# A change to a kernel

A Trainium2 kernel in raw Bass. Each change is traced through the code before it is run; then its result is given, and at the end why.

## The inputs

From the reference program:

~~~python
D_MODEL = 1024
BATCH = 1
SEQ = 1024
DEPTH = 1
DEC_BATCH = 1
DEC_SEQ = 64
PAST_LEN = 1024
CHUNK = 64
Q_BLOCK = 128
H_A = 8
DH_A = 64
H_B = 4
DH_B = 64
DV_B = 2 * DH_B
W_A = H_A * DH_A
W_B = H_B * DV_B
D_FF = 2816
CONV_W = 3
EPS = 1e-6
LAYER_IDX = 1
LAMBDA_INIT = 0.8 - 0.6 * math.exp(-0.3 * (LAYER_IDX - 1))
ALIBI_SLOPES = np.array([2.0 ** (-8.0 * (i + 1) / H_B) for i in range(H_B)], dtype=np.float32)
SPLIT_POINTS = [W_A, 2 * W_A, 3 * W_A, 3 * W_A + H_A,
                3 * W_A + H_A + W_B, 3 * W_A + H_A + 2 * W_B, 3 * W_A + H_A + 3 * W_B,
                3 * W_A + H_A + 3 * W_B + D_MODEL]
N_IN = 3 * W_A + H_A + 3 * W_B + 2 * D_MODEL
kernel_name = 'hybrid_fox_diff_convffn_stream_step'
_drawn_inputs = setup_inputs
def setup_inputs(seed: int = 0) -> dict:
    key = jax.random.key(seed)
    keys = jax.random.split(key, 28)
    def n(i, shape, scale):
        return scale * jax.random.normal(keys[i], shape, jnp.float32)
    return {
        'x_prompt': n(0, (BATCH, SEQ, D_MODEL), 1.0),
        'x_sample': n(1, (DEC_BATCH, DEC_SEQ, D_MODEL), 1.0),
        'cache_a_k': n(2, (DEC_BATCH, PAST_LEN, H_A, DH_A), 1.0),
        'cache_a_v': n(3, (DEC_BATCH, PAST_LEN, H_A, DH_A), 1.0),
        'cache_a_logf': jax.nn.log_sigmoid(2.0 + n(4, (DEC_BATCH, PAST_LEN, H_A), 1.0)),
        'cache_b_k': n(5, (DEC_BATCH, PAST_LEN, H_B, 2, DH_B), 1.0),
        'cache_b_v': n(6, (DEC_BATCH, PAST_LEN, H_B, DV_B), 1.0),
        'state_ffn_conv': n(7, (DEC_BATCH, CONV_W - 1, 2 * D_FF), 1.0),
        'g_attn': 1.0 + n(8, (D_MODEL,), 0.1),
        'w_in': n(9, (D_MODEL, N_IN), D_MODEL ** -0.5),
        'b_f': 2.0 + n(10, (H_A,), 0.5),
        'qn_a': 1.0 + n(11, (DH_A,), 0.1),
        'kn_a': 1.0 + n(12, (DH_A,), 0.1),
        'qn_b': 1.0 + n(13, (DH_B,), 0.1),
        'kn_b': 1.0 + n(14, (DH_B,), 0.1),
        'lambda_q1': n(15, (DH_B,), 0.1),
        'lambda_k1': n(16, (DH_B,), 0.1),
        'lambda_q2': n(17, (DH_B,), 0.1),
        'lambda_k2': n(18, (DH_B,), 0.1),
        'subln_b': 1.0 + n(19, (DV_B,), 0.1),
        'w_oa': n(20, (W_A, D_MODEL), W_A ** -0.5),
        'w_ob': n(21, (W_B, D_MODEL), W_B ** -0.5),
        'w_out': n(22, (D_MODEL, D_MODEL), D_MODEL ** -0.5),
        'g_ffn': 1.0 + n(23, (D_MODEL,), 0.1),
        'w_up': n(24, (D_MODEL, 2 * D_FF), D_MODEL ** -0.5),
        'conv_w': n(25, (CONV_W, 2 * D_FF), CONV_W ** -0.5),
        'conv_b': n(26, (2 * D_FF,), 0.01),
        'w_down': n(27, (D_FF, D_MODEL), D_FF ** -0.5),
    }
def setup_inputs(seed=0):
    import zlib
    import numpy as np
    out = dict(_drawn_inputs(seed))
    spreads = {}
    factors = {'cache_a_logf': 4.407, 'qn_a': 3.28, 'lambda_k2': 4.028, 'conv_b': 8.0}
    for name, (base, spread) in spreads.items():
        noise = np.random.default_rng([zlib.crc32(name.encode()), seed]).standard_normal(out[name].shape)
        drawn = base * np.exp(spread * noise) if base else spread * noise
        out[name] = __import__('jax').numpy.asarray(drawn.astype(out[name].dtype))
    for name, factor in factors.items():
        out[name] = (out[name] * factor).astype(out[name].dtype)
    return out
~~~

## The kernel

This version passes the check below. Parts that the changes do not touch are left out, as marked.

~~~python
import math
from contextlib import ExitStack
import numpy as np
import concourse.bass as bass
from concourse import mybir
F32 = mybir.dt.float32
F32R = mybir.dt.float32r
I32 = mybir.dt.int32
ALU = mybir.AluOpType
ACT = mybir.ActivationFunctionType
AX = mybir.AxisListType.X
P = 128
D = 1024
T_P = 1024
T_S = 64
T = T_P + T_S
PAST = 1024
KB = D // P
DH = 64
H_A = 8
W_A = 512
W_B = 512
D_FF = 2816
FB = D_FF // P
EPS = 1e-6
LAMBDA_INIT = 0.8 - 0.6 * math.exp(-0.3 * (1 - 1))
BIG = 2.0 ** 100
NT = 9
CHUNKS = [(0, 364), (364, 364), (728, 360)]
# ... lines 30 to 33 left out
UNITS = 8
TILES = [7, 8, 6, 5, 4, 3, 2, 1, 0]
# ... lines 36 to 43 stand in the diff
    if kind == "A":
        gaps = {-1: [["Q0"], ["Q1"]], 7: [["Q2"], ["SS0", "K0"]], 8: [["K1"], ["K2"]], 6: [["SS1", "V0"], ["V1"]],
# ... lines 46 to 83 left out
        after = TILES[n + 1] if n + 1 < NT else None
# ... lines 85 to 110 left out
    job, s, grp = {}, {}, {}
    for it in plan:
# ... lines 113 to 121 left out
def build(nc, ins, outs):
# ... lines 123 to 143 left out
    ident = sb("ident", [P, P])
    vecs = sb("vecs", [P, 6 * 44 + 16])
# ... lines 146 to 148 left out
    gain_attn, gain_ffn = vecs[:, 264:272], vecs[:, 272:280]
    small = sb("small", [P, 48])
    eps_t = small[:, 0:1]
    gq_a, gk_a, gq_b, gk_b = (small[:, i:i + 1] for i in range(1, 5))
    sub_g = small[:, 5:6]
    neg_lam = small[:, 6:7]
# ... lines 155 to 166 left out
    banks = [pb(f"bank{i}", [P, 512]) for i in range(2)]
    psS = pb("psS", [P, 3 * 512])
    psT = pb("psT", [P, 2 * 512])
    psO = pb("psO", [P, 512])
    TGROUPS = [range(0, 3), range(3, 6), range(6, 9)]
    ring_u = [banks[0], banks[1], psS[:, 0:512], psS[:, 512:1024], psS[:, 1024:1536], psO]
    ring_d = [banks[0], banks[1], psO]
    three = [psS[:, 512 * c:512 * c + CHUNKS[c][1]] for c in range(3)]
# ... lines 175 to 180 left out
    dist = sb_n("dist", [P, T])
    half_ones = sb_n("half_ones", [P, P])
# ... lines 183 to 185 left out
    xT = sb1("xT", [P, KB, T])
    sq1 = [sb1(f"sq1_{i}", [P, T]) for i in range(2)]
    rstd1 = sb1("rstd1", [P, T])
    rows = sb1("rows", [44, 8, P])
    all_ones = sb1("all_ones", [P, P])
    dist_i = sb1("dist_i", [P, T], I32)
    lamv = sb1("lamv", [P, 4, DH])
    lamt = sb1("lamt", [P, 2 * DH + 4])
    maskf = sb1("maskf", [P, P])
    clog_tm = sb1("clog_tm", [P, 8, H_A])
    clog = sb1("clog", [H_A, PAST])
# ... lines 197 to 230 left out
    wraw3 = [sb3(f"wraw3_{s}", [P, KB, P]) for s in range(2)]
    wsp3 = [[sb3(f"w3_{'hl'[h]}{s}", [P, KB, P], F32R) for h in range(2)] for s in range(2)]
# ... lines 233 to 241 left out
    os_ = [sb3o(f"o_{'hl'[h]}", [P, KB, T], F32R) for h in range(2)]
    gates = [sb3o(f"gate{i}", [P, T]) for i in range(2)]
    mt = [[sb3o(f"m_{'ab'[g]}{x}", [P, 364]) for g in range(2)] for x in range(2)]
    s3o.close()
# ... lines 246 to 261 stand in the diff
    edges = sb5("edges", [P, 4, 2 * FB])
    edge_rows = sb5("edge_rows", [4 * FB, 2, P])
    ct = [sb5(f"ct{i}", [P, TU - 2]) for i in range(2)]
# ... lines 265 to 268 left out
    names = ("ld_vec ld_x ld_xs ld_small ld_clog lf_out c_out x_out "
             "idt cst dst msk vecT vecD xT_f xT_e sq_d ms_f sqrt1 rstd_d xh_s xl_s xh_d pool1 "
             "fz_e fchain lf_d csum_d clT_f clT_e lfT_f lfT_e lam_v lam_a small_d vpad "
             "wraw_s wh_d wl_d pj_f pj_d kcl_d s_f s_d p_d rd_d cb_d t_f th_d tl_d av_f o_d om_d "
# ... lines 273 to 279 stand in the diff
            return
        e.wait_ge(S[name], value)
# ... lines 282 to 291 left out
    J1 = {n: i + 1 for i, n in enumerate(JOBS1)}
# ... lines 293 to 313 left out
    def _(sp):
# ... lines 315 to 354 left out
        base, f0 = 8, 0
        up = w_up.rearrange("(k p) (h j c) -> j h p k c", p=P, c=P, h=2)
        dn = w_down.rearrange("(k p) (i s c) -> i s p k c", p=P, c=P, s=2)
        for ng in GROUPS:
# ... lines 359 to 370 left out
    def _(pool):
        pool.memset(ident[:], 0.0).then_inc(S["idt"], 1)
        pool.wait_ge(S["idt"], 1)
        pool.affine_select(out=ident[:], in_=ident[:], compare_op=ALU.not_equal, fill=1.0, base=0,
# ... lines 375 to 380 stand in the diff
        for i, g in ((6, g_attn), (7, g_ffn)):
            pool.dma_start(rows[0:KB, i, :], g.rearrange("(b c) -> b c", c=P)).then_inc(S["ld_vec"], 16)
# ... lines 383 to 387 left out
        pool.dma_start(bf_t, b_f.rearrange("(p a) -> p a", a=1)).then_inc(S["ld_small"], 16)
# ... lines 389 to 404 stand in the diff
        pool.wait_ge(S["fchain"], 1)
        pool.memset(fones[:], 1.0).then_inc(S["pool1"], 1)
        pool.wait_ge(S["csum_d"], 3)
        pool.dma_start(c_scr[0, :, 0:T_P], csum[:, 0, 0:T_P]).then_inc(S["c_out"], 16)
# ... lines 409 to 467 left out
        for fb in range(KB):
# ... lines 469 to 475 left out
        for fb in range(KB):
# ... lines 477 to 493 left out
    def _(pe):
        def mm(out, w, x, first, last, **kw):
            return pe.matmul(out, w, x, start=first, stop=last, **kw)
        def split_product(out, ws, xs, kblocks, tok, lo=0, hi=None):
            steps = [(k, ab) for k in kblocks for ab in PASSES]
            for i in range(lo, len(steps) if hi is None else hi):
                k, (a, b) = steps[i]
# ... lines 501 to 516 stand in the diff
            pe.wait_ge(S["sq_d"], k + 1)
            if k == 0:
                pe.wait_ge(S["cst"], 1)
            for c, (c0, n) in enumerate(CHUNKS):
# ... lines 521 to 529 stand in the diff
                    if t < 8:
                        r = pe.transpose(out[:, P * (t - t0):P * (t - t0) + P], x_tm[:, t, P * k:P * k + P], ident[:])
                    else:
                        r = pe.transpose(out, x_tm[0:T_S, 8, P * k:P * k + P], ident[0:T_S, 0:T_S])
# ... lines 534 to 540 stand in the diff
            c0, m = CHUNKS[c]
            return split_product(bank[:, 0:m], wsp[slot], xn, range(KB), slice(c0, c0 + m), lo, hi)
        def transposed(bank, src, tiles, tail_rows=T_S):
# ... lines 544 to 547 left out
        def job(name, n, idx, base_of, U=None, lo=0, hi=None):
# ... lines 549 to 573 left out
            elif kind in ("NQ", "NK"):
                if name == "NQ0":
                    pe.wait_ge(S["rt_d"], 1 if U is None else U.u + 2)
                pe.sem_inc(S["hold_pe"], 1)
                for j, t in enumerate(TGROUPS[c]):
                    m = T_S if t == 8 else P
                    for h in range(2):
                        src = root[0:m, t, "QK".index(kind[1]), h:h + 1].broadcast_to([m, DH])
# ... lines 582 to 592 left out
            elif kind == "OT":
# ... lines 594 to 597 left out
                for j, t in enumerate(TGROUPS[c]):
                    r = pe.transpose(bank[:, P * j:P * j + P], o_tm[:, t, :], ident[:])
            r.then_inc(S["pj_f"], 1)
# ... lines 601 to 610 stand in the diff
                        n = T_S if t == 8 else P
                        r = pe.transpose(psO[0:n, 8 * t:8 * t + 8], logf[:, P * t:P * t + n], ident[0:H_A, 0:H_A])
                    r.then_inc(S["lfT_f"], 1)
        def body(U):
            u = U.u
            begun = None
            for it in U.plan:
# ... lines 618 to 648 left out
                elif it[0] == "T":
# ... lines 650 to 656 left out
                    src = sc[m]
# ... lines 658 to 664 left out
                elif it[0] == "AV":
# ... lines 666 to 677 left out
                    for x, (src, kb, tb, nk) in enumerate(parts):
                        last = x == len(parts) - 1
                        mm(psO[:, 0:2 * w], pt[0][0:nk, tb, :], src[0:nk, kb, :, vc], x == 0, False)
# ... lines 681 to 700 stand in the diff
        pe.wait_ge(S["m_l"], 3 * KB)
        pe.wait_ge(S["on4"], 1)
# ... lines 703 to 709 stand in the diff
            for c, (c0, m) in enumerate(CHUNKS):
                j = 3 * fb + c
                wait(pe, "x1_d", j - 1)
                split_product(banks[j % 2][:, 0:m], wsp3[fb % 2], ms, range(KB), slice(c0, c0 + m)).then_inc(S["wo_f"], 1)
# ... lines 714 to 751 stand in the diff
                            x = 3 * s + part
                            pe.wait_ge(S["yT_free"], i * 6 + (x + 1))
                            if part == 0:
                                pe.wait_ge(S["dn_free"], i * 6 + (24 * gi + 3 * s + 6))
                            for j, t in enumerate(TGROUPS[part]):
# ... lines 757 to 762 stand in the diff
        def copy(out, in_, **kw):
            return act.activation(out, in_, ACT.Copy, **kw)
        act.wait_ge(S["idt"], 2)
        copy(ident_r[:], ident[:]).then_inc(S["idr"], 1)
        act.wait_ge(S["msk"], 2)
# ... lines 768 to 779 stand in the diff
                act.wait_ge(S[used_sem], used)
            return value
        for k in range(KB):
# ... lines 783 to 788 stand in the diff
            act.activation(rstd1[:, c0:c0 + n], three[c], ACT.Sqrt, bias=eps_t).then_inc(S["sqrt1"], 1)
# ... lines 790 to 795 left out
        for k in range(KB):
            act.wait_ge(S["xh_d"], k + 1)
# ... lines 798 to 803 stand in the diff
            u = 0 if U is None else U.u + 1
            act.wait_ge(S["pj_f"], n)
            if kind in ("F", "Q", "K", "V", "G0", "G1"):
                c0, m = CHUNKS[c]
                src, tok = bank[:, 0:m], slice(c0, c0 + m)
# ... lines 809 to 836 left out
            elif kind in ("VT", "KT"):
                dst = v_tm if kind == "VT" else k_tm
# ... lines 839 to 890 left out
        for it in PROLOGUE_PLAN:
            if isinstance(it, str):
                evacuate(it, J1[it], J1[it], lambda name: J1[name])
                if it == "V2":
                    act.wait_ge(S["lfT_f"], 1)
# ... lines 896 to 901 stand in the diff
                act.activation(fa[:], fa[:], ACT.Exp, scale=-1.0).then_inc(S["fz_e"], 1)
                act.wait_ge(S["fz_e"], 2)
                act.activation(fa[:], fa[:], ACT.Ln, bias=one_t[0:H_A]).then_inc(S["fz_e"], 1)
# ... lines 905 to 993 left out
        for fb in range(KB):
            act.wait_ge(S["x1_d"], 3 * fb + 3)
# ... lines 996 to 1010 stand in the diff
        for gi, ng in enumerate(GROUPS):
            if gi:
                act.wait_ge(S["dn_f"], 24 * gi)
            with act.Fori(0, ng) as i:
# ... lines 1015 to 1041 stand in the diff
            pair += ng
            f0 += ng
            final = gi == len(GROUPS) - 1
# ... lines 1045 to 1048 left out
            def down(i):
                for s in range(2):
                    if not (final and isinstance(i, int) and i == 3):
                        act.wait_ge(S[f"w3_s{s}"], i * 16 + (64 + 16 * (pair + 2)))
                        act.wait_ge(S["dn_f"], i * 6 + (24 * gi + 3 * s + 3))
                        copy(wsp3[s][0][:], wraw3[s][:]).then_inc(S["w3h"], 1)
                    if final:
                        wait(act, f"y_o{s}", i * 32)
                        for part in range(3):
                            act.wait_ge(S["yT_f"], i * 6 + (3 * s + part + 1))
                            bank = (psT[:, 0:512], psT[:, 512:1024], psS[:, 0:512])[part]
                            whole = 3 if part < 2 else 2
                            r = copy(y_tm[s][:, 3 * part:3 * part + whole, :],
                                     bank[:, 0:whole * P].rearrange("p (t c) -> p t c", c=P))
                            if part == 2:
                                r = copy(y_tm[s][0:T_S, 8, :], bank[0:T_S, 2 * P:3 * P])
                            r.then_inc(S["yT_free"], 1)
# ... lines 1066 to 1075 left out
    def _(dve):
        chain = [0]
        def link(ins, name="fchain"):
            chain[0] += 1
            ins.then_inc(S["dchain"], 1)
            dve.wait_ge(S["dchain"], chain[0])
        def high_of(t):
            return t.bitcast(F32)
        def rest(out, in_, high):
# ... lines 1085 to 1090 stand in the diff
        dve.tensor_scalar(sub_g, sub_g, 1.0 - LAMBDA_INIT, None, ALU.mult).then_inc(S["small_d"], 1)
        dve.tensor_tensor(lamt[:, 0:DH], lamv[:, 0, :], lamv[:, 1, :], ALU.mult).then_inc(S["lam_v"], 1)
        dve.tensor_tensor(lamt[:, DH:2 * DH], lamv[:, 2, :], lamv[:, 3, :], ALU.mult).then_inc(S["lam_v"], 1)
# ... lines 1094 to 1108 stand in the diff
            dve.wait_ge(S["wh_d"], number)
            rest(wsp[slot][1][:], wraw[:], wsp[slot][0][:]).then_inc(S["wl_d"], 1)
# ... lines 1111 to 1150 left out
        for it in PROLOGUE_PLAN:
            if isinstance(it, str):
# ... lines 1153 to 1158 stand in the diff
                dve.tensor_tensor(logf[:], fz[:], fa[:], ALU.subtract).then_inc(S["lf_d"], 1)
                dve.wait_ge(S["lf_d"], 1)
# ... lines 1161 to 1290 left out
        for fb in range(KB):
            for c, (c0, m) in enumerate(CHUNKS):
                j = 3 * fb + c
                dve.wait_ge(S["wo_f"], j + 1)
                if c == 0:
                    dve.wait_ge(S[f"ld_xi{fb % 2}"], 16 * (fb // 2 + 1))
# ... lines 1297 to 1327 stand in the diff
                                             ALU.mult, ALU.add).then_inc(S["c1_d"], 1)
                    gap = TU - 2 - T_P
                    dve.tensor_copy(edges[:, :, b].rearrange("p (a r) -> p a r", r=2),
                                    ub[h][:, T_P:T_P + 2 * gap].rearrange("p (a r) -> p a r", r=gap)[:, :, 0:2]
                                    ).then_inc(S["edge_d"], 1)
# ... lines 1333 to 1346 stand in the diff
            def down(i):
                for s in range(2):
                    for c, (c0, m) in enumerate(CHUNKS):
                        x = 3 * s + c
                        dve.wait_ge(S["dn_f"], i * 6 + (24 * gi + x + 1))
                        now = x1[:, i * 2 + s, c0:c0 + m]
                        out = y_blk[s][:, c0:c0 + m] if final else now
                        dve.tensor_tensor(out, ring_d[x % 3][:, 0:m], now, ALU.add).then_inc(S["dn_free"], 1)
                    if not (final and isinstance(i, int)):
                        dve.wait_ge(S["w3h"], i * 2 + (blk + 3 + s))
                        rest(wsp3[s][1][:], wraw3[s][:], wsp3[s][0][:]).then_inc(S["w3l"], 1)
# ... lines 1358 to 1373 left out
def kernel(**inputs):
# ... lines 1375 to 1380 left out
    for name in _INS:
        a = _np.ascontiguousarray(inputs[name])
        arrays[f"in_{name}"] = a
        ins.append(nc.dram_tensor(f"in_{name}", a.shape, _mybir.dt.from_np(a.dtype), kind="ExternalInput").ap())
# ... lines 1385 to 1389 left out
~~~

## The check

Each version is built for the chip and then run in the instruction-level simulator with its race detector on. The run must end, and the outputs must be finite and agree with the reference within bounds. A version can fail by a data race, a semaphore race, a deadlock, NaN or inf, wrong values, a read of memory that it has not written, or a refusal by the build. The simulator fills memory that was never written with NaN and refuses most reads of bytes that still belong to an earlier tile.

## Change 1, to the kernel above

~~~diff
--- before.py
+++ after.py
@@ -36,8 +36,8 @@
 GROUPS = [6, 6, 5, 5]
 PASSES = [(0, 0), (0, 1), (1, 0)]
 PROLOGUE_PLAN = [("W", "F"), ("W", "Q"), "F0", "F1", "F2", ("FORGET",), ("W", "K"), "Q0", "Q1", "Q2", ("W", "V"),
-                 "K0", "K1", "K2", "SS0", "SS1", ("NORM",), "V0", "V1", "V2", "NQ0", "NQ1", "NQ2", "NK0", "NK1", "NK2",
-                 ("SCALE",), "VT0", "VT1", "VT2", "KT0", "KT1", "KT2", ("SPLIT",), "KC0", "KC1", ("WFIRST",)]
+                 "K0", "K1", "K2", "SS0", "SS1", ("NORM",), "V0", "NQ0", "NQ1", "NQ2", "NK0", "NK1", "NK2", ("SCALE",),
+                 "V1", "KT0", "KT1", "KT2", "V2", "VT0", "VT1", "VT2", ("SPLIT",), "KC0", "KC1", ("WFIRST",)]
 PROLOGUE_JOBS = [x for x in PROLOGUE_PLAN if isinstance(x, str)]
 PROLOGUE_BLOCKS = {"F": (1, 1), "Q": (2, 0), "K": (3, 1), "V": (4, 0)}
 def unit_plan(kind, nxt):
@@ -246,16 +246,18 @@
     s4 = ExitStack()
     sb4, _ = alloc(s4)
     x1 = sb4("x1", [P, KB, T])
+    rstd4 = sb4("rstd4", [P, T])
     ones4 = sb4("ones4", [P, P])
     x_in = [sb4(f"x_in{i}", [P, T]) for i in range(2)]
     sq4 = [sb4(f"sq4_{i}", [P, T]) for i in range(2)]
-    rstd4 = sb4("rstd4", [P, T])
+    sums_out = [psT[:, 0:CHUNKS[0][1]], psT[:, 512:512 + CHUNKS[1][1]], psO[:, 0:CHUNKS[2][1]]]
     s4.close()
     s3m.close()
     s5 = ExitStack()
     sb5, _ = alloc(s5)
     x2s = [sb5(f"x2_{'hl'[h]}", [P, KB, T], F32R) for h in range(2)]
     sb5("x1_stays", [P, KB, T])
+    sb5("rstd4_stays", [P, T])
     gsp = [sb5(f"g_{'hl'[h]}", [P, max(GROUPS), T], F32R) for h in range(2)]
     TU = T + 4
     ub = [sb5(f"u{i}", [P, NT * P + 8]) for i in range(2)]
@@ -273,7 +275,7 @@
              "rs_d of_d sq_rt rt_d norm_d sph_d spl_d vch_d vcl_d dch st_v st_k st_g0 st_g1 st_o ld_vc ld_kc ld_cum "
              "w3_s0 w3_s1 w3h w3l ld_o0 ld_o1 oh_d ol_d mg_f mg_d ld_g gmul m_h m_l ld_xi0 ld_xi1 wo_f x1_d sq4_d "
              "ms4_f sqrt4 r4_d t4_s x2h x2l on4 up_f up_free u_free edge_d edge_o edgeT_f edgeT_e ct_a c1_d silu_d gm_d gh_d gl_free dn_f dn_free "
-             "dst_a dst_m idr ms_pad hold_pe yT_f yT_free y_o0 y_o1 pads hold_dve hold_pool dchain").split()
+             "dst_a dst_m idr ms_pad hold_pe state_d yT_f yT_free y_o0 y_o1 pads hold_dve hold_pool dchain").split()
     S = {n: sem(n) for n in names}
     def wait(e, name, value):
         if isinstance(value, int) and value <= 0:
@@ -375,6 +377,16 @@
                            pattern=[[-1, P]], channel_multiplier=1).then_inc(S["idt"], 1)
         pool.memset(all_ones[:], 1.0 / D).then_inc(S["cst"], 1)
         pool.memset(eps_t, EPS).then_inc(S["cst"], 1)
+        pool.iota(dist_i[:], pattern=[[-1, T]], base=T - P, channel_multiplier=1).then_inc(S["dst"], 1)
+        pool.memset(half_ones[:], 0.0).then_inc(S["cst"], 1)
+        pool.wait_ge(S["cst"], 3)
+        pool.memset(half_ones[0:DH, 0:DH], 1.0 / DH).then_inc(S["cst"], 1)
+        pool.memset(half_ones[DH:P, DH:P], 1.0 / DH).then_inc(S["cst"], 1)
+        pool.wait_ge(S["cst"], 5)
+        pool.memset(maskf[:], 0.0).then_inc(S["msk"], 1)
+        pool.wait_ge(S["msk"], 1)
+        pool.affine_select(out=maskf[:], in_=maskf[:], compare_op=ALU.is_ge, fill=BIG, base=0,
+                           pattern=[[-1, P]], channel_multiplier=1).then_inc(S["msk"], 1)
         for i in range(6):
             src = [conv_w[0], conv_w[1], conv_w[2], conv_b, st_conv[0, 0], st_conv[0, 1]][i]
             pool.dma_start(rows[:, i, :], src.rearrange("(b c) -> b c", c=P)).then_inc(S["ld_vec"], 16)
@@ -389,16 +401,6 @@
         for i, l in enumerate((l_q1, l_k1, l_q2, l_k2)):
             pool.dma_start(lamv[:, i, :], l.rearrange("(a d) -> a d", a=1).broadcast_to([P, DH])).then_inc(S["ld_small"], 16)
         pool.dma_start(clog_tm[:], c_alogf.rearrange("o (t p) h -> (o p) t h", p=P)).then_inc(S["ld_clog"], 16)
-        pool.iota(dist_i[:], pattern=[[-1, T]], base=T - P, channel_multiplier=1).then_inc(S["dst"], 1)
-        pool.memset(half_ones[:], 0.0).then_inc(S["cst"], 1)
-        pool.wait_ge(S["cst"], 3)
-        pool.memset(half_ones[0:DH, 0:DH], 1.0 / DH).then_inc(S["cst"], 1)
-        pool.memset(half_ones[DH:P, DH:P], 1.0 / DH).then_inc(S["cst"], 1)
-        pool.wait_ge(S["cst"], 5)
-        pool.memset(maskf[:], 0.0).then_inc(S["msk"], 1)
-        pool.wait_ge(S["msk"], 1)
-        pool.affine_select(out=maskf[:], in_=maskf[:], compare_op=ALU.is_ge, fill=BIG, base=0,
-                           pattern=[[-1, P]], channel_multiplier=1).then_inc(S["msk"], 1)
         for k in range(KB):
             pool.wait_ge(S["xT_e"], 3 * k + 3)
             pool.dma_start(x_scr[k], xT[:, k, :]).then_inc(S["x_out"], 16)
@@ -501,16 +503,6 @@
                 r = mm(out, ws[a][:, k, :], xs[b][:, k, tok], i == 0, i == len(steps) - 1)
             return r
         pe.wait_ge(S["idt"], 2)
-        pe.wait_ge(S["ld_vec"], 16 * 8)
-        for i in range(6):
-            pe.transpose(psO[:, 44 * i:44 * i + 44], rows[0:44, i, :], ident[0:44, 0:44])
-        for i in (6, 7):
-            r = pe.transpose(psO[:, 264 + 8 * (i - 6):272 + 8 * (i - 6)], rows[0:KB, i, :], ident[0:KB, 0:KB])
-        r.then_inc(S["vecT"], 1)
-        pe.wait_ge(S["ld_clog"], 16)
-        for t in range(8):
-            r = pe.transpose(psT[0:H_A, P * t:P * t + P], clog_tm[:, t, :], ident[:])
-        r.then_inc(S["clT_f"], 1)
         pe.wait_ge(S["ld_x"], 16)
         pe.wait_ge(S["ld_xs"], 16)
         def square_sums(k):
@@ -521,9 +513,6 @@
                 r = mm(three[c], all_ones[:], sq1[k % 2][:, c0:c0 + n], k == 0, k == KB - 1)
             r.then_inc(S["ms_f"], 1)
         for k in range(KB):
-            if k == 0:
-                pe.wait_ge(S["clT_e"], 1)
-                pe.wait_ge(S["vecD"], 1)
             for part, (t0, t1, out) in enumerate(((0, 4, psT[:, 0:512]), (4, 8, psT[:, 512:1024]), (8, 9, psO[:, 0:T_S]))):
                 wait(pe, "xT_e", 3 * (k - 1) + part + 1)
                 for t in range(t0, t1):
@@ -534,7 +523,18 @@
                 r.then_inc(S["xT_f"], 1)
             if k >= 1:
                 square_sums(k - 1)
+        pe.wait_ge(S["ld_vec"], 16 * 8)
+        pe.wait_ge(S["xT_e"], 3 * KB)
+        for i in range(6):
+            pe.transpose(psO[:, 44 * i:44 * i + 44], rows[0:44, i, :], ident[0:44, 0:44])
+        for i in (6, 7):
+            r = pe.transpose(psO[:, 264 + 8 * (i - 6):272 + 8 * (i - 6)], rows[0:KB, i, :], ident[0:KB, 0:KB])
+        r.then_inc(S["vecT"], 1)
         square_sums(KB - 1)
+        pe.wait_ge(S["ld_clog"], 16)
+        for t in range(8):
+            r = pe.transpose(psT[0:H_A, P * t:P * t + P], clog_tm[:, t, :], ident[:])
+        r.then_inc(S["clT_f"], 1)
         def proj(bank, block_no, slot, c, lo, hi):
             if c == 0 and lo == 0:
                 pe.wait_ge(S["wl_d"], block_no)
@@ -601,10 +601,15 @@
         for it in PROLOGUE_PLAN:
             if isinstance(it, str):
                 if it == "F0":
-                    pe.wait_ge(S["xl_s"], KB)
-                job(it, J1[it], J1[it], lambda name: J1[name])
-                if it == "F2":
-                    pass
+                    pe.wait_ge(S["wl_d"], 1)
+                    for k in range(KB):
+                        pe.wait_ge(S["xl_s"], k + 1)
+                        for c in range(2):
+                            r = proj(banks[c], 1, PROLOGUE_BLOCKS["F"][1], c, 3 * k, 3 * k + 3)
+                            if k == KB - 1:
+                                r.then_inc(S["pj_f"], 1)
+                elif it != "F1":
+                    job(it, J1[it], J1[it], lambda name: J1[name])
                 if it == "V2":
                     pe.wait_ge(S["lf_d"], 1)
                     for t in range(NT):
@@ -681,20 +686,31 @@
                         r = mm(psO[:, 0:w], pt[1][0:nk, tb, :], src[0:nk, kb, 0, vc], False, last)
                     r.then_inc(S["av_f"], 1)
         units(pe, body)
-        pe.wait_ge(S["ol_d"], UNITS)
-        pe.wait_ge(S["o_d"], 108)
+        def branch(s, x, tok, g, begin=False):
+            out = (psS, psT)[g][:, 512 * x:512 * x + tok.stop - tok.start]
+            for k in range(4):
+                if begin:
+                    pe.wait_ge(S["ol_d"], 4 * g + k + 1)
+                r = split_product(out, wsp3[s], os_, range(4 * g, 4 * g + 4), tok, 3 * k, 3 * k + 3)
+            return r
         def merge(i):
             for s in range(2):
                 n3 = i * 2 + s
                 pe.wait_ge(S["w3l"], n3 + 1)
+                begin = isinstance(i, int) and s == 0
+                if begin:
+                    for c in range(2):
+                        branch(s, c, slice(CHUNKS[c][0], sum(CHUNKS[c])), 0, True)
                 for c, (c0, m) in enumerate(CHUNKS):
                     j = i * 6 + (3 * s + c)
                     if not isinstance(i, int) or j >= 2:
                         pe.wait_ge(S["gmul"], j - 1)
                     x = (3 * s + c) % 2
                     tok = slice(c0, c0 + m)
-                    split_product(psS[:, 512 * x:512 * x + m], wsp3[s], os_, range(0, 4), tok)
-                    split_product(psT[:, 512 * x:512 * x + m], wsp3[s], os_, range(4, 8), tok).then_inc(S["mg_f"], 1)
+                    if not begin or c == 2:
+                        branch(s, x, tok, 0)
+                    branch(s, x, tok, 1, begin and c == 0).then_inc(S["mg_f"], 1)
+        pe.wait_ge(S["o_d"], 108)
         merge(0)
         with pe.Fori(1, 4) as i:
             merge(i)
@@ -703,7 +719,7 @@
         def sums4(fb):
             pe.wait_ge(S["sq4_d"], fb + 1)
             for c, (c0, n) in enumerate(CHUNKS):
-                r = mm(three[c], ones4[:], sq4[fb % 2][:, c0:c0 + n], fb == 0, fb == KB - 1)
+                r = mm(sums_out[c], ones4[:], sq4[fb % 2][:, c0:c0 + n], fb == 0, fb == KB - 1)
             r.then_inc(S["ms4_f"], 1)
         for fb in range(KB):
             pe.wait_ge(S["w3l"], KB + fb + 1)
@@ -714,38 +730,54 @@
             if fb >= 1:
                 sums4(fb - 1)
         sums4(KB - 1)
-        pe.wait_ge(S["x2l"], KB)
-        pe.wait_ge(S["sqrt4"], 3)
+        pe.wait_ge(S["x1_d"], 3 * KB)
         blk, f0 = 2 * KB, 0
         for gi, ng in enumerate(GROUPS):
             pe.wait_ge(S["dn_free"], 24 * gi + 3)
-            with pe.Fori(0, ng) as i:
-                for h in range(2):
-                    pe.wait_ge(S["w3l"], i * 2 + (blk + h + 1))
+            def up(i, h):
+                pe.wait_ge(S["w3l"], i * 2 + (blk + h + 1))
+                for c, (c0, m) in enumerate(CHUNKS):
+                    x = 3 * h + c
+                    pe.wait_ge(S["up_free"], i * 6 + (6 * f0 + x + 1))
+                    split_product(ring_u[x][:, 0:m], wsp3[h], x2s, range(KB), slice(c0, c0 + m)
+                                  ).then_inc(S["up_f"], 1)
+            if gi == 0:
+                pe.wait_ge(S["w3l"], blk + 1)
+                pe.wait_ge(S["up_free"], 6)
+                for k in range(KB):
+                    pe.wait_ge(S["x2l"], k + 1)
                     for c, (c0, m) in enumerate(CHUNKS):
-                        x = 3 * h + c
-                        n = i * 6 + (6 * f0 + x)
-                        pe.wait_ge(S["up_free"], n + 1)
-                        split_product(ring_u[x][:, 0:m], wsp3[h], x2s, range(KB), slice(c0, c0 + m)
-                                      ).then_inc(S["up_f"], 1)
+                        r = split_product(ring_u[c][:, 0:m], wsp3[0], x2s, range(KB), slice(c0, c0 + m), 3 * k, 3 * k + 3)
+                        if k == KB - 1:
+                            r.then_inc(S["up_f"], 1)
+                pe.wait_ge(S["sqrt4"], 3)
+                up(0, 1)
+            with pe.Fori(1 if gi == 0 else 0, ng) as i:
+                up(i, 0)
+                up(i, 1)
             f0 += ng
             blk += 2 * ng
-            pe.wait_ge(S["gl_free"], f0 + 1)
+            final = gi == len(GROUPS) - 1
+            pe.wait_ge(S["gl_free"], f0)
             pe.wait_ge(S["up_free"], 6 * f0 + 6)
-            if f0 == FB:
-                pe.wait_ge(S["edge_d"], 2 * FB)
-                for x in range(2):
-                    pe.transpose(psT[0:4 * FB, 512 * x:512 * x + P], edges[:, 2 * x:2 * x + 2, :].rearrange("p r b -> p (r b)"),
-                                 ident[:]).then_inc(S["edgeT_f"], 1)
-            with pe.Fori(0, 4) as i:
+            def down(i):
                 for s in range(2):
                     pe.wait_ge(S["w3l"], i * 2 + (blk + s + 1))
                     for c, (c0, m) in enumerate(CHUNKS):
                         x = 3 * s + c
                         pe.wait_ge(S["dn_free"], i * 6 + (24 * gi + x + 1))
-                        split_product(ring_d[x % 3][:, 0:m], wsp3[s], gsp, range(ng), slice(c0, c0 + m)
+                        split_product(ring_d[c][:, 0:m], wsp3[s], gsp, range(ng), slice(c0, c0 + m), 0, 3 * ng - 3)
+                    if isinstance(i, int) and s == 0:
+                        pe.wait_ge(S["edge_d"], 2 * FB)
+                        for x in range(2):
+                            pe.transpose(psT[0:4 * FB, 512 * x:512 * x + P],
+                                         edges[:, 2 * x:2 * x + 2, :].rearrange("p r b -> p (r b)"),
+                                         ident[:]).then_inc(S["edgeT_f"], 1)
+                    pe.wait_ge(S["gl_free"], f0 + 1)
+                    for c, (c0, m) in enumerate(CHUNKS):
+                        split_product(ring_d[c][:, 0:m], wsp3[s], gsp, range(ng), slice(c0, c0 + m), 3 * ng - 3
                                       ).then_inc(S["dn_f"], 1)
-                    if gi == len(GROUPS) - 1:
+                    if final:
                         if s == 0:
                             pe.wait_ge(S["edgeT_e"], 2)
                         for part, out in enumerate((psT[:, 0:512], psT[:, 512:1024], psS[:, 0:512])):
@@ -757,6 +789,10 @@
                                 n = T_S if t == 8 else P
                                 r = pe.transpose(out[0:n, P * j:P * j + P], y_blk[s][:, P * t:P * t + n], ident[:])
                             r.then_inc(S["yT_f"], 1)
+            if final:
+                down(0)
+            with pe.Fori(1 if final else 0, 4) as i:
+                down(i)
             blk += 8
     @block.scalar
     def _(act):
@@ -768,12 +804,6 @@
         copy(mask_r[:], maskf[:]).then_inc(S["idr"], 1)
         act.wait_ge(S["dst"], 1)
         act.activation(dist[:], dist_i[:], ACT.Abs).then_inc(S["dst_a"], 1)
-        act.wait_ge(S["vecT"], 1)
-        copy(vecs[:, 0:280], psO[:, 0:280]).then_inc(S["vecD"], 1)
-        act.wait_ge(S["clT_f"], 1)
-        copy(clog[:], psT[0:H_A, 0:PAST]).then_inc(S["clT_e"], 1)
-        act.wait_ge(S["lam_v"], 3)
-        act.activation(lamt[:, 130:132], lamt[:, 128:130], ACT.Exp).then_inc(S["lam_a"], 1)
         def split_w(value, used_sem, used):
             act.wait_ge(S["wraw_s"], value * 16)
             if used_sem:
@@ -783,6 +813,8 @@
             for part, (a, b, src) in enumerate(((0, 512, psT[:, 0:512]), (512, 1024, psT[:, 512:1024]), (1024, T, psO[:, 0:T_S]))):
                 act.wait_ge(S["xT_f"], 3 * k + part + 1)
                 copy(xT[:, k, a:b], src).then_inc(S["xT_e"], 1)
+        act.wait_ge(S["vecT"], 1)
+        copy(vecs[:, 0:280], psO[:, 0:280]).then_inc(S["vecD"], 1)
         act.wait_ge(S["ms_f"], KB)
         act.wait_ge(S["cst"], 2)
         for c, (c0, n) in enumerate(CHUNKS):
@@ -798,6 +830,8 @@
             copy(xn[0][:, k, :], sq1[k % 2][:]).then_inc(S["xh_s"], 1)
             if k == 3:
                 w_high(0, 2)
+                act.wait_ge(S["clT_f"], 1)
+                copy(clog[:], psT[0:H_A, 0:PAST]).then_inc(S["clT_e"], 1)
         def evacuate(name, n, idx, base_of, U=None):
             bank = banks[(idx - 1) % 2]
             kind, c = name[:-1], int(name[-1])
@@ -896,6 +930,8 @@
                     copy(lf_tm[:, 0:8, :], psO[:, 0:64].rearrange("p (t h) -> p t h", h=8))
                     copy(lf_tm[0:T_S, 8, :], psO[0:T_S, 64:72]).then_inc(S["lfT_e"], 1)
             elif it[0] == "FORGET":
+                act.wait_ge(S["lam_v"], 3)
+                act.activation(lamt[:, 130:132], lamt[:, 128:130], ACT.Exp).then_inc(S["lam_a"], 1)
                 act.wait_ge(S["pj_d"], J1["F2"])
                 act.activation(fa[:], fz[:], ACT.Abs).then_inc(S["fz_e"], 1)
                 act.wait_ge(S["fz_e"], 1)
@@ -996,15 +1032,13 @@
             wait(act, "ms4_f", fb - 1)
             act.activation(sq4[fb % 2][:], x1[:, fb, :], ACT.Square).then_inc(S["sq4_d"], 1)
             w3_high(fb % 2, 128 + 16 * (fb // 2 + 2), "wo_f", 3 * fb + 3)
+        act.wait_ge(S["wo_f"], 3 * KB)
+        for k in range(KB):
+            copy(x2s[0][:, k, :], x1[:, k, :], scale=gain_ffn[:, k:k + 1]).then_inc(S["x2h"], 1)
         act.wait_ge(S["ms4_f"], KB)
         for c, (c0, n) in enumerate(CHUNKS):
-            act.activation(rstd4[:, c0:c0 + n], three[c], ACT.Sqrt, bias=eps_t).then_inc(S["sqrt4"], 1)
-        for k in range(KB):
-            act.wait_ge(S["t4_s"], k + 1)
-            copy(x2s[0][:, k, :], sq4[k % 2][:]).then_inc(S["x2h"], 1)
-        act.sem_inc(S["up_free"], 6)
+            act.activation(rstd4[:, c0:c0 + n], sums_out[c], ACT.Sqrt, bias=eps_t).then_inc(S["sqrt4"], 1)
         act.sem_inc(S["yT_free"], 3)
-        act.wait_ge(S["x2l"], KB)
         act.wait_ge(S["pads"], 4)
         pair, f0 = 8, 0
         state = cstate.rearrange("p (r b) -> p b r", r=2)
@@ -1015,27 +1049,18 @@
                 done = i * 6 + 6 * f0
                 for h in range(2):
                     act.wait_ge(S["u_free"], i * 2 + (2 * f0 + h + 1))
-                    copy(ub[h][:, T_P + 2:T_P + 4], state[:, i + (f0 + FB * h), :])
-                    for c, (c0, m) in enumerate(CHUNKS):
-                        x = 3 * h + c
-                        act.wait_ge(S["up_f"], i * 6 + (6 * f0 + x + 1))
-                        src = ring_u[x]
-                        if c < 2:
-                            r = copy(ub[h][:, c0 + 2:c0 + 2 + m], src[:, 0:m])
-                        else:
-                            copy(ub[h][:, c0 + 2:T_P + 2], src[:, 0:T_P - c0])
-                            r = copy(ub[h][:, T_P + 4:TU], src[:, T_P - c0:m])
-                        r.then_inc(S["up_free"], 1)
-                    act.wait_ge(S[f"w3_s{h}"], i * 16 + (64 + 16 * (pair + 2)))
-                    copy(wsp3[h][0][:], wraw3[h][:]).then_inc(S["w3h"], 1)
-                    if h == 1:
-                        act.wait_ge(S["u_free"], i * 2 + (2 * f0 + 3))
-                        act.activation(ct[0][:], ct[0][:], ACT.Silu).then_inc(S["silu_d"], 1)
+                    copy(ub[h][:, T_P + 2:T_P + 4], state[:, i + (f0 + FB * h), :]).then_inc(S["state_d"], 1)
+                    act.wait_ge(S["state_d"], i * 2 + (2 * f0 + h + 1))
                     act.wait_ge(S["up_free"], i * 6 + (6 * f0 + 3 * h + 9))
                     act.wait_ge(S["gl_free"], i + (f0 + 1))
                     b = i + (f0 + FB * h)
                     act.activation(ct[h][:], ub[h][:, 2:TU], ACT.Identity, scale=taps[2][:, bass.ds(b, 1)],
                                    bias=cbias[:, bass.ds(b, 1)]).then_inc(S["ct_a"], 1)
+                    if h == 1:
+                        act.wait_ge(S["u_free"], i * 2 + (2 * f0 + 3))
+                        act.activation(ct[0][:], ct[0][:], ACT.Silu).then_inc(S["silu_d"], 1)
+                    act.wait_ge(S[f"w3_s{h}"], i * 16 + (64 + 16 * (pair + 2)))
+                    copy(wsp3[h][0][:], wraw3[h][:]).then_inc(S["w3h"], 1)
                 act.wait_ge(S["gm_d"], i + (f0 + 1))
                 copy(gsp[0][:, i, 0:T_P], ct[1][:, 0:T_P])
                 copy(gsp[0][:, i, T_P:T], ct[1][:, T_P + 2:TU - 2]).then_inc(S["gh_d"], 1)
@@ -1085,6 +1110,12 @@
             return dve.tensor_tensor(out, in_, high_of(high), ALU.subtract)
         dve.memset(one_t, 1.0)
         dve.memset(meansq[:, 8, :, :], 1.0).then_inc(S["ms_pad"], 1)
+        dve.wait_ge(S["dst_a"], 1)
+        dve.memset(dist[0:DH, T - DH:T], BIG).then_inc(S["dst_m"], 1)
+        for k in range(KB):
+            dve.wait_ge(S["xT_e"], 3 * k + 3)
+            wait(dve, "ms_f", k - 1)
+            dve.tensor_tensor(sq1[k % 2][:], xT[:, k, :], xT[:, k, :], ALU.mult).then_inc(S["sq_d"], 1)
         dve.wait_ge(S["ld_small"], 16 * 14)
         dve.tensor_scalar(gq_a, gq_a, -DH ** -0.5, None, ALU.mult)
         dve.tensor_scalar(gq_b, gq_b, -DH ** -0.5, None, ALU.mult)
@@ -1094,15 +1125,6 @@
         dve.wait_ge(S["lam_v"], 2)
         dve.tensor_reduce(out=lamt[:, 128:130], in_=lamt[:, 0:128].rearrange("p (a d) -> p a d", a=2),
                           axis=AX, op=ALU.add).then_inc(S["lam_v"], 1)
-        dve.wait_ge(S["lam_a"], 1)
-        link(dve.tensor_tensor(neg_lam, lamt[:, 131:132], lamt[:, 130:131], ALU.subtract))
-        link(dve.tensor_scalar(neg_lam, neg_lam, -LAMBDA_INIT, None, ALU.add))
-        dve.wait_ge(S["dst_a"], 1)
-        dve.memset(dist[0:DH, T - DH:T], BIG).then_inc(S["dst_m"], 1)
-        for k in range(KB):
-            dve.wait_ge(S["xT_e"], 3 * k + 3)
-            wait(dve, "ms_f", k - 1)
-            dve.tensor_tensor(sq1[k % 2][:], xT[:, k, :], xT[:, k, :], ALU.mult).then_inc(S["sq_d"], 1)
         dve.wait_ge(S["sqrt1"], 3)
         link(dve.reciprocal(rstd1[:], rstd1[:]))
         def w_low(slot, number):
@@ -1153,6 +1175,9 @@
                 if it[:2] == "KC":
                     cached_k_low(J1[it], banks[(J1[it] - 1) % 2], int(it[2]))
             elif it[0] == "FORGET":
+                dve.wait_ge(S["lam_a"], 1)
+                link(dve.tensor_tensor(neg_lam, lamt[:, 131:132], lamt[:, 130:131], ALU.subtract))
+                link(dve.tensor_scalar(neg_lam, neg_lam, -LAMBDA_INIT, None, ALU.add))
                 dve.wait_ge(S["fz_e"], 3)
                 dve.tensor_scalar(fz[:], fz[:], 0.0, None, ALU.min).then_inc(S["fchain"], 1)
                 dve.wait_ge(S["fchain"], 1)
@@ -1297,31 +1322,35 @@
                 dve.tensor_tensor(x1[:, fb, c0:c0 + m], banks[j % 2][:, 0:m], x_in[fb % 2][:, c0:c0 + m],
                                   ALU.add).then_inc(S["x1_d"], 1)
             w3_low(fb % 2, KB + 2 + fb + 1)
+        dve.sem_inc(S["up_free"], 6)
+        dve.sem_inc(S["dn_free"], 3)
+        dve.wait_ge(S["x1_d"], 3 * KB)
+        for k in range(KB):
+            dve.wait_ge(S["x2h"], k + 1)
+            dve.scalar_tensor_tensor(x2s[1][:, k, :], x1[:, k, :], gain_ffn[:, k:k + 1], high_of(x2s[0][:, k, :]),
+                                     ALU.mult, ALU.subtract).then_inc(S["x2l"], 1)
         dve.wait_ge(S["sqrt4"], 3)
         link(dve.reciprocal(rstd4[:], rstd4[:]))
-        dve.wait_ge(S["x1_d"], 3 * KB)
-        def x2_scaled(k):
-            wait(dve, "x2l", k - 1)
-            dve.scalar_tensor_tensor(sq4[k % 2][:], x1[:, k, :], gain_ffn[:, k:k + 1], rstd4[:],
-                                     ALU.mult, ALU.mult).then_inc(S["t4_s"], 1)
-        def x2_low(k):
-            dve.wait_ge(S["x2h"], k + 1)
-            rest(x2s[1][:, k, :], sq4[k % 2][:], x2s[0][:, k, :]).then_inc(S["x2l"], 1)
-        x2_scaled(0)
-        for k in range(1, KB):
-            x2_scaled(k)
-            x2_low(k - 1)
-        x2_low(KB - 1)
         for h in range(2):
             dve.memset(ub[h][:, 0:2], 0.0).then_inc(S["pads"], 1)
             dve.memset(ct[h][:, 0:2], 0.0).then_inc(S["pads"], 1)
         dve.sem_inc(S["u_free"], 2)
         dve.sem_inc(S["gl_free"], 1)
-        dve.sem_inc(S["dn_free"], 3)
         blk, f0 = 2 * KB, 0
         for gi, ng in enumerate(GROUPS):
             with dve.Fori(0, ng) as i:
                 for h in range(2):
+                    dve.wait_ge(S["u_free"], i * 2 + (2 * f0 + h + 1))
+                    for c, (c0, m) in enumerate(CHUNKS):
+                        x = 3 * h + c
+                        dve.wait_ge(S["up_f"], i * 6 + (6 * f0 + x + 1))
+                        src = ring_u[x]
+                        if c < 2:
+                            r = dve.tensor_tensor(ub[h][:, c0 + 2:c0 + 2 + m], src[:, 0:m], rstd4[:, c0:c0 + m], ALU.mult)
+                        else:
+                            dve.tensor_tensor(ub[h][:, c0 + 2:T_P + 2], src[:, 0:T_P - c0], rstd4[:, c0:T_P], ALU.mult)
+                            r = dve.tensor_tensor(ub[h][:, T_P + 4:TU], src[:, T_P - c0:m], rstd4[:, T_P:T], ALU.mult)
+                        r.then_inc(S["up_free"], 1)
                     b = i + (f0 + FB * h)
                     dve.wait_ge(S["ct_a"], i * 2 + (2 * f0 + h + 1))
                     dve.scalar_tensor_tensor(ct[h][:], ub[h][:, 1:TU - 1], taps[1][:, bass.ds(b, 1)], ct[h][:],
@@ -1333,14 +1362,17 @@
                     dve.wait_ge(S["c1_d"], i * 2 + (2 * f0 + h + 1))
                     dve.scalar_tensor_tensor(ct[h][:], ub[h][:, 0:TU - 2], taps[0][:, bass.ds(b, 1)], ct[h][:],
                                              ALU.mult, ALU.add).then_inc(S["u_free"], 1)
-                    dve.wait_ge(S["w3h"], i * 2 + (blk + 3 + h))
-                    rest(wsp3[h][1][:], wraw3[h][:], wsp3[h][0][:]).then_inc(S["w3l"], 1)
+                    if h == 0:
+                        dve.wait_ge(S["w3h"], i * 2 + (blk + 3))
+                        rest(wsp3[0][1][:], wraw3[0][:], wsp3[0][0][:]).then_inc(S["w3l"], 1)
                 dve.wait_ge(S["silu_d"], i + (f0 + 1))
                 dve.wait_ge(S["u_free"], i * 2 + (2 * f0 + 4))
                 dve.tensor_tensor(ct[1][:], ct[0][:], ct[1][:], ALU.mult).then_inc(S["gm_d"], 1)
                 dve.wait_ge(S["gh_d"], i + (f0 + 1))
                 rest(gsp[1][:, i, 0:T_P], ct[1][:, 0:T_P], gsp[0][:, i, 0:T_P])
                 rest(gsp[1][:, i, T_P:T], ct[1][:, T_P + 2:TU - 2], gsp[0][:, i, T_P:T]).then_inc(S["gl_free"], 1)
+                dve.wait_ge(S["w3h"], i * 2 + (blk + 4))
+                rest(wsp3[1][1][:], wraw3[1][:], wsp3[1][0][:]).then_inc(S["w3l"], 1)
             f0 += ng
             blk += 2 * ng
             final = gi == len(GROUPS) - 1
~~~

### Trace

1. Hunks in diff order.
 - `PROLOGUE_PLAN`: V1 and V2 move behind SCALE; KT comes before VT.
 - `rstd4` moves next to `x1`; `sums_out` is psT's two banks plus psO; `rstd4_stays` is added to s5.
 - `state_d` is added.
 - Pool: iota, `half_ones` and `maskf` move before the DMAs.
 - PE: vector and clog transposes move behind the x transposes; the `clT_e` and `vecD` waits are removed.
 - F0 and F1 run block by block on both banks.
 - Merge: `branch` with per-block `ol_d` waits.
 - `sums4` writes `sums_out`; the first up product runs per k; down is split before its last block; the edge transposes move into `down(0)`.
 - ACT: `vecs`, `clog` and the lambda Exp move; `x2s` high is made without rstd; evacuation of up leaves ACT.
 - DVE: squares come earlier, lambda later, x2 low is fused, evacuation multiplies by `rstd4`, and the slot 1 low moves after `gl_free`.

2. Do the early Pool constants still count the same? `cst` goes 1 (`all_ones`), 2 (`eps_t`), 3, 4, 5. PE waits 1, ACT waits 2, Pool waits 3 and 5. The order is unchanged, and nothing moved depends on a DMA.

3. Can vector transposes overwrite psO before the last x tail is read? PE waits `xT_e` 24, the copy of k=7 part 2, before writing psO. ACT reads it after `vecT`. Meanwhile `square_sums(7)` writes psS and the clog transposes write psT, which are other banks. psT was also drained by `xT_e` 24.

4. The removed waits: what now orders later psO and psT writes after ACT's two copies? F0 waits `xl_s` 1 to 8, and the low half of block k has to follow ACT's `xh_s`. The `vecs` copy precedes `sqrt1`, and the clog copy sits at k==3, before `xh_s` 5. ACT is strict FIFO by the Trainium skill's page on TensorE. The lines incrementing `xl_s` are left out. The next printed psO write is at V2, after F2's evacuation on ACT (`pj_d` of F2). DVE reads of `gain_attn` come after `sqrt1` 3, which ACT raises after the `vecs` copy.
 Is there a cycle at k==3? ACT waits `clT_f`; PE raises it without needing any `xh_s`. None.

5. Lambda: DVE writes `lamt` (`lam_v` 3) after its squares. ACT's Exp in FORGET waits `lam_v` 3, and DVE's FORGET waits `lam_a` 1. DVE reached 3 before `sqrt1`, so no loop forms. `link` counts in program order, so its values follow the new place.

6. F0/F1: idx 1 and 2 give `banks[0]` and `banks[1]`. For k=0 steps 0..2 start each bank; k=7 covers 21..23, the stop, with `pj_f` 1 for c=0 and 2 for c=1. Two open groups that both start in one bank and quadrant would be a fault, but these are separate banks. Slot 1 and block 1 match `PROLOGUE_BLOCKS["F"]`.

7. Plan order: NQ0 waits `rt_d` 1, and NORM precedes it in the plan. Indices come through `J1`, so banks follow the new order and the job count is unchanged. SCALE, SPLIT and the job bodies are left out; a hidden wait written for KT2 last cannot be excluded, nor is one visible.

8. Merge. s=0, i=0: `branch(0,0)` waits `ol_d` 1..4 for blocks 0..3 into psS[0:364]; c=1 goes to psS at 512. Then g=1, c=0 waits `ol_d` 5..8 and fills psT[0:364], `mg_f` 1; c=1 gives 2. c=2 (j=2, x=0) waits `gmul` 1 and runs both. s=1, c=0: j=3, x=1, `gmul` 2. Nothing is written twice before its evacuation. `pe.wait_ge(S["o_d"], 108)` still precedes `merge(0)`, as does w3l 1 inside it. Whether `ol_d` rises in block order is in lines left out; `UNITS` = 8 matches the eight blocks.

9. `sums_out`: is psT or psO still being read? PE has waited `m_l` 24, which ends merge reads of psT; psO's last AV read is under `o_d` 108. Sizes 364, 364 and 360 each fit one bank.

10. `x2s` lies where s3m closes, presumably over `ms`. ACT overwrites after `act.wait_ge(S["wo_f"], 3 * KB)`, which ends PE's reads of `ms`. `x1` is complete by `x1_d` 24 in ACT's fb=7 trip. DVE's low half waits `x2h` k+1, and `x1*gain - high` is the right rest. The Copy's `[P,1]` scale is an operand ACTIVATE takes.
 Does rstd commute? It scales per token, after the product over D, and the up weights mix only D. State columns are stored raw and stay unscaled. The values agree.

11. `rstd4` memory: x2s 69632 + x1 34816 places `rstd4_stays` directly behind `x1_stays`, as in s4, provided s5 starts x2s bytes below s4, which `x1_stays` already needs. gsp then covers `ones4`, `x_in` and `sq4`; ACT writes gsp only after `ms4_f` 8 and `gm_d`.
 Space: s5 grows by 4352 bytes per partition. Printed parts are 69632+34816+4352+52224+9280+704+1024+8720 = 180752, plus weights 24576 = 205328, of about 212992. The hidden allocations prevent a total; this stays open.

12. First up product: PE waits `x1_d` 24, so banks 0 and 1 are drained; `up_free` 6 and w3l 17 (x1 loop ends at w3l 18). `ring_u[0..2]` = two banks and psS[0:512], whose merge reads ended with `m_l`. DVE's `sem_inc` need not mean completion, but `x1_d` supplies it. `up(0,1)` uses psS and psO; `pe.wait_ge(S["sqrt4"], 3)` ends ACT's read of psO. ACT raises `sqrt4` without `x2l`, so there is no cycle.

13. Steady loop, i=0, h=0: DVE waits `u_free` 1 and `up_f` 1..3, writes ub[2:366], [366:730], [730:1026] and [1028:1092], `up_free` 7..9. ACT writes [1026:1028], `state_d` 1, waits it, then `up_free` 9, reads ub, `ct_a` 1. DVE's tap reads wait `ct_a`, which covers its own evacuation and ACT's state columns. ACT overwrites wsp3[0] after `up_free` 9, so PE has finished slot 0; w3h 19 lets DVE make w3l 19.
 h=1: `up_free` 12, `ct_a` 2, `u_free` 3, Silu, w3h 20, then `gm_d`, `gh_d`, `gl_free` 2, w3l 20. ACT's w3h 20 precedes its wait on `gm_d`, so DVE's later wait on it is satisfied. i=1: DVE needs `u_free` 3 and 4, PE `up_free` 7 and w3l 19. i=5 repeats with +6 and +2. DVE reads one PSUM input and one SBUF input, which is legal.

14. Down: after f0=6, `gl_free` 6 means five blocks are finished, and steps 0..14 use blocks 0..4. `gl_free` 7 guards block 5. Three groups sit in three banks; s=1, c=0 waits `dn_free` 4, raised after `dn_f` 1, so it can be met.
 Final group: w3l 61 and `dn_free` 73..75 (3+72) precede the edge transposes into psT. ACT must finish its up loop before reading them; PE's transposes do not depend on that read. psT was last read at `sqrt4`. No circle forms.

15. No failure follows from the printed lines. The riskiest access is up's write to psO over the sums, closed by `sqrt4` 3; next is x2h over `ms`, closed by `wo_f` 24. Open remain the s5 space total and hidden prologue waits after the reorder. The forecast is a pass.

Verdict before the run: it passes the check (chance of passing: 77 in 100).

### Result

The version passed the check.

## Why change 1 passed

A near version failed with a data race:

~~~text
RaceCondition: Single-core race (core 0)
READ(u0) without proper synchronization with prior op WRITE(u0) which is Activation instruction #936, but this READ is only synchronized with Activation instructions through #935.
Prior Instruction I-9151 : ACT Activation out=[dt.float32@u0_set+1026:[[1160, 128], [1, 2]]] in=[dt.float32@vecs_set:R[Activation_tmp_9149][[280, 128], [44, 2]], 0, 1, 0] func=ActivationFunctionType.Copy 
[cut]
~~~

From that version to this one (the hunks that bear on the fault; 16 others are left out):

~~~diff
--- before.py
+++ after.py
@@ -276,5 +276,5 @@
              "w3_s0 w3_s1 w3h w3l ld_o0 ld_o1 oh_d ol_d mg_f mg_d ld_g gmul m_h m_l ld_xi0 ld_xi1 wo_f x1_d sq4_d "
              "ms4_f sqrt4 r4_d t4_s x2h x2l on4 up_f up_free u_free edge_d edge_o edgeT_f edgeT_e ct_a c1_d silu_d gm_d gh_d gl_free dn_f dn_free "
-             "dst_a dst_m idr ms_pad hold_pe yT_f yT_free y_o0 y_o1 pads hold_dve hold_pool dchain").split()
+             "dst_a dst_m idr ms_pad hold_pe state_d yT_f yT_free y_o0 y_o1 pads hold_dve hold_pool dchain").split()
     S = {n: sem(n) for n in names}
     def wait(e, name, value):
@@ -1047,5 +1050,6 @@
                 for h in range(2):
                     act.wait_ge(S["u_free"], i * 2 + (2 * f0 + h + 1))
-                    copy(ub[h][:, T_P + 2:T_P + 4], state[:, i + (f0 + FB * h), :])
+                    copy(ub[h][:, T_P + 2:T_P + 4], state[:, i + (f0 + FB * h), :]).then_inc(S["state_d"], 1)
+                    act.wait_ge(S["state_d"], i * 2 + (2 * f0 + h + 1))
                     act.wait_ge(S["up_free"], i * 6 + (6 * f0 + 3 * h + 9))
                     act.wait_ge(S["gl_free"], i + (f0 + 1))
~~~

The easiest place to break is the two state columns of `ub`. In the kernel before, ACT wrote every column of `ub[h]` that its Identity activation reads, and its last `copy` incremented `up_free`, so ACT's wait for `up_free` before the Identity activation also covered the earlier state copy. Now DVE raises `up_free` after its multiply by `rstd4`, so that wait says nothing about ACT's own write. The new pair keeps it right: `.then_inc(S["state_d"], 1)` on the copy and `act.wait_ge(S["state_d"], i * 2 + (2 * f0 + h + 1))`.

The near version lacks this pair. The message names a WRITE of `u0` at offset 1026 with two elements per partition, which is `ub[0][:, T_P + 2:T_P + 4]`, written by Activation #936. The reader is synchronized only through #935. The cut message does not print the reader; it is likely the Identity activation on `ub[h][:, 2:TU]`, the next ACT instruction.

With that reader, the message gives the simulator's rule: program order on ACT does not count as completion of an earlier write. The Trainium skill's VectorE page gives the same rule for DVE, and a stale read of a ScalarE accumulator output. Whether this read would be stale on a chip: not run.

The trace in hindsight. The forecast was right. Step 13 decided it: it followed "`state_d` 1, waits it" before the read of `ub`. Step 15 ranked psO and `x2h` as the riskiest accesses and left this one out.

One number is false, in step 14: "w3l 61". `blk` starts at 16 and grows by 12+8, 12+8, 10+8 and 10, giving 84, so `down(0)` in the final group waits for `w3l` 85. The order argument is unaffected.

Steps 4, 7, 8, 10 and 11 rested partly on left-out lines: the increments of `xl_s`, the job bodies, the order of `ol_d`, the addresses and the space total. The pass settles the space total, and in the simulator the prologue reorder and the `x2s` and `rstd4` overlays.

To carry over. When evacuation of a buffer moves to another engine and the old engine still writes part of that buffer, check that a wait or an explicit drain still covers this remaining write before the old engine reads it back, because the moved semaphore by itself no longer covers it.
